# A change to a kernel

A Trainium2 kernel in raw Bass. Each change is traced through the code before it is run; then its result is given, and at the end why.

## The inputs

From the reference program:

~~~python
D_MODEL = 1024
BATCH = 1
SEQ = 256
DEPTH = 1
N_Q_HEADS = 16
N_KV_HEADS = 2
HEAD_DIM = 64
Q_PER_KV = N_Q_HEADS // N_KV_HEADS
WINDOW = 128
BLOCK = 128
ROPE_THETA = 500000.0
ROPE_DIM = HEAD_DIM // 4
ATTN_W = N_Q_HEADS * HEAD_DIM
KV_W = N_KV_HEADS * HEAD_DIM
CONV_CH = D_MODEL
CONV_WIDTH = 31
D_FF = 2816
PLE_DIM = 256
EPS = 1e-6
NEG_INF = -1e30
SPLIT_SIZES = (ATTN_W, KV_W, KV_W, 2 * CONV_CH, 2 * D_MODEL)
D_IN = sum(SPLIT_SIZES)
N_MOD = 9
GLA_HEADS = 4
GLA_DK = D_MODEL // 2
GLA_DV = D_MODEL
GLA_HK = GLA_DK // GLA_HEADS
GLA_HV = GLA_DV // GLA_HEADS
GLA_RANK = 16
GLA_TAU = 16.0
GLA_CHUNK = 64
FOX_HEADS = 16
FOX_HD = D_MODEL // FOX_HEADS
FOX_W = FOX_HEADS * FOX_HD
Q_BLOCK = 128
SPLITS = (GLA_DK, GLA_DK, GLA_DV, GLA_RANK, GLA_DV, FOX_W, FOX_W, FOX_W, FOX_HEADS, D_MODEL, D_MODEL)
IN_COLS = 2 * GLA_DK + 2 * GLA_DV + GLA_RANK + 3 * FOX_W + FOX_HEADS + 2 * D_MODEL
_drawn_inputs = setup_inputs
def setup_inputs(seed=0):
    out = dict(first_inputs(seed))
    for name, value in second_inputs(seed + 1).items():
        if name != "x":
            out[name + "_2"] = value
    return out
def setup_inputs(seed=0):
    import zlib
    import numpy as np
    out = dict(_drawn_inputs(seed))
    spreads = {}
    factors = {'mix_norm': 2.753,
     'q_norm': 8.0,
     'k_norm': 8.0,
     'sinks': 32.934,
     'dw_b': 4.133,
     'conv_ln_g': 3.019,
     'conv_ln_b': 8.0,
     'ffn2_norm': 3.12,
     'ple_gate_norm': 42.515,
     'g_post_2': 12.546,
     'b_a_2': 6.257,
     'b_f_2': 64.0,
     'g_gla_2': 29.6,
     'ple_norm': 6.191,
     'w_pb_2': 4.959}
    for name, (base, spread) in spreads.items():
        noise = np.random.default_rng([zlib.crc32(name.encode()), seed]).standard_normal(out[name].shape)
        drawn = base * np.exp(spread * noise) if base else spread * noise
        out[name] = __import__('jax').numpy.asarray(drawn.astype(out[name].dtype))
    for name, factor in factors.items():
        out[name] = (out[name] * factor).astype(out[name].dtype)
    return out
~~~

## The kernel

This version passes the check below. Parts that the changes do not touch are left out, as marked.

~~~python
from contextlib import ExitStack
import concourse.bass as bass
from concourse import mybir
F32 = mybir.dt.float32
F32R = mybir.dt.float32r
BF16 = mybir.dt.bfloat16
I32 = mybir.dt.int32
ALU = mybir.AluOpType
ACT = mybir.ActivationFunctionType
AX = mybir.AxisListType.X
P = 128
S = 256
T = S // P
D = 1024
KC = D // P
FF = 2816
FC = FF // P
HALF = 256
UPB = FF // HALF
UNIT = 1024
RING = 8
# ... lines 22 to 26 left out
HD = 64
GH = 4
# ... lines 29 to 96 left out
def two_blocks(nc, A, consts, out):
    ctx = ExitStack()
    with ctx:
        at = [nc.sbuf_base + 31 & ~31]
        def place(name, shape, dt=F32, base=None):
            size = 1
            for n in shape[1:]:
                size *= n
            size *= 2 if dt == BF16 else 4
            if base is None:
                base = at[0]
                at[0] += size + 31 & ~31
            return nc.alloc_sbuf_tensor_at(name, shape, dt, offset=base), base, base + (size + 31 & ~31)
        def keep(name, shape, dt=F32):
            return place(name, shape, dt)[0]
        raw, RAW0, e = place("raw", [P, RING, UNIT])
        w_lo, _, _ = place("w_lo", [P, RING, UNIT], F32R, RAW0)
        w_hi = keep("w_hi", [P, RING, UNIT], F32R)
        x = keep("x", [P, T, D])
        a_hi = keep("a_hi", [P, KC, S], F32R)
        a_lo = keep("a_lo", [P, KC, S], F32R)
        b_hi, B0, _ = place("b_hi", [P, KC, S], F32R)
        b_lo = keep("b_lo", [P, KC, S], F32R)
        m_hi, _, _ = place("m_hi", [P, D], F32R, B0)
        m_lo, _, _ = place("m_lo", [P, D], F32R, B0 + 8192)
        GT, GT0, _ = place("GT", [P, 3, D])
# ... lines 123 to 127 left out
        csil = keep("csil", [P, KC])
        gain0 = keep("gain0", [P, KC])
        modA = keep("modA", [P, 3, KC])
        modB = keep("modB", [P, 3, KC])
        gq, GQ0, _ = place("gq", [P, HD])
        scaled_ident, _, _ = place("scaled_ident", [P, P], F32, GQ0)
        gk = keep("gk", [P, HD])
        sinkb = keep("sinkb", [P, NH])
# ... lines 136 to 145 stand in the diff
        nsink = keep("nsink", [P, NH])
        epsb = keep("epsb", [P, 3])
        half_ss = keep("half_ss", [P, 2])
        first_half = keep("first_half", [P, 4])
        root_bias = keep("root_bias", [P, 4])
        kd, KD0, _ = place("kd", [P, GH * S])
        shift, _, _ = place("shift", [P, KC, P], F32, KD0)
        junk, _, _ = place("junk", [P, D], F32, B0 + 12288)
        ys, _, _ = place("ys", [P, 2, 512], F32, KD0)
        ys_lo, _, _ = place("ys_lo", [P, 2, 512], F32R, KD0)
        at[0] += (RAW0 - at[0]) % 256
        ARENA2 = at[0]
        ada, ADA0, _ = place("ada", [P, 3, D])
        acc_m, ACC0, _ = place("acc_m", [P, 2, D])
        brow, BROW0, _ = place("brow", [1, D])
        ft, _, e = place("ft", [P, T, NFT], F32, GT0 + 4 * D)
        ft_lo, _, _ = place("ft_lo", [P, T, NFT], F32R, GT0 + 4 * D)
        ft_hi, _, e = place("ft_hi", [P, T, NFT], F32R, e)
        fw, _, e = place("fw", [96, NFT], F32, e)
        fws, _, e = place("fws", [96, NFT], F32R, e)
        assert e <= GT0 + 12 * D
        spec, _, _ = place("spec", [P, 2, 3, 512], F32, ADA0)
        fi, _, e = place("fi", [P, 3, S], F32, ACC0)
        fi_lo, _, _ = place("fi_lo", [P, 3, S], F32R, ACC0)
        fi_hi, _, e = place("fi_hi", [P, 3, S], F32R, e)
        ytmp, _, e = place("ytmp", [P, 512], F32, e)
        assert e <= BROW0
        ysq, _, _ = place("ysq", [P, 2, 512], F32, ACC0)
        y3, _, _ = place("y3", [M3 + 1, 2, 512], F32, BROW0)
        y3_lo, _, _ = place("y3_lo", [M3 + 1, 2, 512], F32R, BROW0)
        ARENA = at[0] + (RAW0 - at[0]) % 256
        hid_hi, _, e = place("hid_hi", [P, FC, S], F32R, ARENA)
        hid_raw, HR0, _ = place("hid_raw", [P, FC * S], F32, e)
        hid_lo, _, e = place("hid_lo", [P, FC, S], F32R, HR0)
        HB = e
        h, _, _ = place("h", [P, T, D], F32, HB)
        sg, _, e = place("sg", [P, 2, T, HALF], F32, HB)
        hid, _, e = place("hid", [P, 2, T, P], F32, e)
        turned_even, _, END = place("turned_even", [P, 4, 2, P], F32, e)
        turned_odd, _, _ = place("turned_odd", [P, 4, 2, P], F32, KD0)
        assert END <= nc.sbuf_usable_end, (END, nc.sbuf_usable_end)
        prow, _, e = place("prow", [NROW, D], F32, ARENA)
        grow8, _, _ = place("grow8", [KC, P], F32, e)
        csg, _, e = place("csg", [P, 2, T, HALF], F32, ARENA)
        cub, _, e = place("cub", [P, 2, T, HALF], F32, e)
# ... lines 191 to 197 left out
        wraw, _, v = place("wraw", [96, D], F32, U1)
        wst, _, v = place("wst", [96, D], F32R, v)
        assert v <= e
        qkv, Q0, e = place("qkv", [P, T, 1280], F32, e)
        gates, _, e = place("gates", [P, T, 2 * D], F32, e)
        lns, _, e = place("lns", [P, 16], F32, e)
        assert e <= END, (e, END)
        qT, _, _ = place("qT", [P, KC, S], F32, ARENA)
        cf, _, _ = place("cf", [P, KC, S], F32, ARENA)
        qsq, _, e = place("qsq", [P, T, 18, HD], F32, B0)
        rope, _, e = place("rope", [P, T, 4, 18, 8], F32, e)
        assert e <= GT0
        pr, _, e = place("pr", [P, 2, 512], F32, B0)
        pt, _, e = place("pt", [P, 2, 512], F32, e)
        kTz, _, e = place("kTz", [P, 2, 2, S], F32, e)
        kdup, _, e = place("kdup", [P, T, 2, 2, HD], F32, e)
        qs, _, e = place("qs", [P, T, NH], F32, e)
        nqs, _, e = place("nqs", [P, T, NH], F32, e)
        assert e <= GT0
        emb, _, e = place("emb", [P, T, D], F32, ARENA)
        grow, _, _ = place("grow", [P, D], F32, B0 + 4096)
        pin, _, _ = place("pin", [P, T, 256], F32, B0 + 12288)
        va, _, e = place("va", [P, T, D], F32, ARENA2)
        ra, _, e = place("ra", [P, T, D], F32, e)
        gates2, _, _ = place("gates2", [P, T, 2 * D], F32, ARENA2)
        qa, QA0, e = place("qa", [P, GH, S], F32, e)
        ka, _, e = place("ka", [P, GH, S], F32, e)
        ggla, _, e = place("ggla", [P, D], F32, e)
        bc, _, e = place("bc", [P, GH, S], F32, e)
        AT, _, e = place("AT", [P, 3, GH, P], F32, e)
        qb, _, e = place("qb", [AUG, NH, S], F32, e)
        kb, _, e = place("kb", [AUG, NH, S], F32, e)
        vb, _, e = place("vb", [P, T, D], F32, e)
        ga_ss, _, e = place("ga_ss", [P, 5, 8], F32, e)
        assert e <= nc.sbuf_usable_end
        glam, _, _ = place("glam", [P, NGLA, P], F32, GT0)
        zt, _, _ = place("zt", [P, T, 512], F32, B0)
        ya, _, e = place("ya", [P, GH, S], F32, B0 + 4096)
        la, _, e = place("la", [P, GH, S], F32, e)
        assert e <= GT0
        dd, _, e = place("dd", [P, 2, 512], F32, B0)
        gtmp, _, e = place("gtmp", [P, 512], F32, e)
        qk, _, e = place("qk", [P, GH * S], F32, e)
        lf, _, e = place("lf", [P, 3, T, NH], F32, B0 + 12288)
        Frow, _, e = place("Frow", [NH, 2, S], F32, e)
        smT, _, e = place("smT", [32, S], F32, e)
        assert e <= GT0
        pr2, _, e = place("pr2", [P, 2, 512], F32, QA0)
        pt2, _, e = place("pt2", [P, 2, 512], F32, e)
        oat, _, e = place("oat", [P, T, D], F32, e)
        ps = ctx.enter_context(nc.psum_tensor("ps", [P, 8, 512], F32))
        def acc(t, s):
            return ps[:, 2 * t + s, :]
# ... lines 251 to 261 left out
        def behind(t):
            return ps[:, 4 + 2 * t:6 + 2 * t, :].rearrange("p b n -> p (b n)")
# ... lines 264 to 267 left out
        def sem(name):
            if name not in sems:
                sems[name] = ctx.enter_context(nc.semaphore(name))
            return sems[name]
# ... lines 272 to 292 left out
        def ffn_units(wgu, wdn):
            up = [cols_units(wgu, j * HALF, 2 * HALF, FF + j * HALF) for j in range(UPB)]
            return up[0], row_units(wdn)
        ffn = [None] * 4
        ffn[0] = ffn_units(A["ffn1_wgu"][0], A["ffn1_wdown"][0])
# ... lines 298 to 310 left out
        ffn[1] = ffn_units(A["ffn2_wgu"][0], A["ffn2_wdown"][0])
        u_pp = row_units(A["ple_proj"][0])
        u_pg = row_units(A["ple_gate_w"][0])
        ffn[2] = ffn_units(A["w_gu1_2"][0], A["w_dn1_2"][0])
# ... lines 315 to 321 left out
        units.append(([v[:, :, 2048:2064], v[:, :, 6160:6176]], KC, 32))
# ... lines 323 to 325 left out
        u_pa = row_units(A["w_pa_2"][0])
        u_pb = row_units(A["w_pb_2"][0])
        u_wo2 = row_units(A["w_out_2"][0])
# ... lines 329 to 358 stand in the diff
            def __init__(self, part):
                self.part, self.at = part, 0
            def to(self, n):
                while self.at < min(n + LEAD, NU):
                    self.part(self.at)
                    self.at += 1
        NORM = {"f0": 0, "mix": 1, "f1": 2, "gate": 3, "f2": 4, "mix2": 5, "f3": 6}
        TURN = {"f0": 0, "mix": 1, "att": 2, "merge": 3, "f1": 4, "gate": 5, "f2": 6, "mix2": 7, "oa": 8, "att2": 9, "merge2": 10, "f3": 11}
# ... lines 367 to 376 left out
        FFN = ["f0", "f1", "f2", "f3"]
# ... lines 378 to 385 left out
        def pss_at(key, t, half=1):
            return {"f2": 2, "mix2": 6}[key] + 2 * t + half + 1 if key != "f3" else 10 + t + 1
        def ss_at(key, t, half=1):
# ... lines 389 to 393 left out
        def turn_to(key, t, c, n=1):
# ... lines 395 to 416 left out
        GROUPS = [(0, 4 * i, 4, 1) for i in range(4)] + [(1, 2 * i, 2, 2) for i in range(8)]
# ... lines 418 to 421 left out
        def score_bank(i):
            n, h0, nh, nk = GROUPS[i]
            return ps[:, 4, :].rearrange("p (h b k) -> p h b k", h=nh, b=nk)
        def mask_of(i, first):
            n, h0, nh, nk = GROUPS[i]
# ... lines 427 to 436 left out
            return sink_exps(i - 1) - 1
        @block.sync
# ... lines 439 to 449 stand in the diff
                    sp.dma_start(dst[:, :, 0:n // 2], src[0]).then_inc(landed[land_at[u]], 16)
                    sp.dma_start(dst[:, :, n // 2:n], src[1]).then_inc(landed[land_at[u]], 16)
            def gather_hidden(f, m, part, parts):
                n = min(2, UPB - 2 * m)
                if part == 0:
                    sp.wait_ge(sem("blocks_turned"), f * UPB + min(2 * m + 2, UPB))
                dst = gathered(m).rearrange("p (i b n) -> p i b n", i=4, b=n)
                for k in range(16 // parts * part, 16 // parts * (part + 1)):
                    i, q = k // 4, k % 4
                    sp.dma_start(dst[32 * q:32 * q + 32, i], turned(m)[32 * i:32 * i + 32, q, 0:n]).then_inc(sem(f"gathered{m % 2}"), 16)
# ... lines 460 to 482 left out
                    sp.wait_ge(sem("x_ready"), 25 + 2 * t + n)
# ... lines 484 to 486 left out
        def _(pool):
# ... lines 488 to 494 left out
            def tile_hi(key):
                g = MODS[key]
                for c, n in ((0, 1), (1, 1), (2, 2), (4, 2), (6, 2)):
                    pool.wait_ge(sem("shifted"), KC * T * g + c + n)
                    pool.tensor_copy(a_hi[:, c:c + n, 0:P], shift[:, c:c + n, :]).then_inc(sem("first_hi" if c == 0 else "act_hi"), 1)
# ... lines 500 to 554 left out
            tile_hi("f2")
            load_ada(2 * ADA_F + 3, 3 * ADA_F)
            tile_hi("mix2")
            pool.wait_ge(sem("x_ready"), 20)
# ... lines 559 to 565 left out
            tile_hi("f3")
        @block.scalar
        def _(act):
# ... lines 569 to 575 stand in the diff
                if tables[0] >= 1:
                    act.wait_ge(sem("table_used"), tables[0])
                tables[0] += 1
                act.activation(epsb[:, 1:2], epsb[:, 0:1], f).then_inc(sem("table_used"), 1)
            def square_root(key, dst, src, scale):
                act.activation(dst, src, ACT.Sqrt, scale=0.25 * scale, bias=epsb[:, 0:1]).then_inc(sem("sqrt_ready"), 1)
            def post_tile(key, t):
                act.activation(junk[:, :], wide(t), ACT.Square, accum_out=pss[:, t:t + 1]).then_inc(sem("pss_ready"), 1)
                act.wait_ge(sem("pss_ready"), pss_at(key, t))
                square_root(f"{key}_post{t}", rt[:, 1, t:t + 1], pss[:, t:t + 1], 1.0 / D)
            def post_squares(t, half):
                of = first_half[:, t:t + 1] if half == 0 else pss[:, t:t + 1]
                act.activation(junk[:, 512 * half:512 * half + 512], acc(t, half), ACT.Square, accum_out=of).then_inc(sem("pss_ready"), 1)
# ... lines 589 to 592 left out
                    act.wait_ge(sem("x_ready"), 4 * (NORM[key] - 1) + 2 * t + half + 1)
                    act.activation(h[:, t, c], x[:, t, c], ACT.Square, accum_out=of).then_inc(sem("ss_ready"), 1)
# ... lines 595 to 600 left out
                act.wait_ge(sem("x_ready"), 4 * q - 2 + 2 * t)
                act.activation(h[:, t, :], x[:, t, :], ACT.Square, accum_out=ss[:, t:t + 1]).then_inc(sem("ss_ready"), 1)
            def norm_root(key, t):
                act.wait_ge(sem("ss_ready"), ss_at(key, t))
# ... lines 605 to 609 left out
                    act.activation(h[:, t, :], x[:, t, :], ACT.Square, accum_out=ss[:, t:t + 1]).then_inc(sem("ss_ready"), 1)
            def tile_hi(key, t, c0=0, c1=KC):
                n = group(key)
                for c in range(c0, c1, n):
                    act.wait_ge(sem("turned"), 8 * TURN[key] + 4 * t + (c + n) // 2)
                    dst = a_hi[:, c:c + n, t * P:(t + 1) * P]
                    if key in MODS:
                        g = MODS[key]
                        if t == 1:
                            act.wait_ge(sem("act_lo"), 8 * TURN[key] + (c + n) // 2)
                        for k in range(c, c + n):
                            act.activation(shift[:, k, :], turn_to(key, t, k), ACT.Identity, scale=modA[:, g, k:k + 1], bias=modB[:, g, k:k + 1])                               .then_inc(sem("shifted"), 1)
                            if t == 1 and c == 0:
                                act.wait_ge(sem("shifted"), KC * (T * g + t) + k + 1)
                                act.activation(dst[:, k, :], shift[:, k, :], ACT.Copy).then_inc(sem("first_hi" if k == 0 else "act_hi"), 1)
                        if t == 0 or c == 0:
                            continue
                        act.wait_ge(sem("shifted"), KC * (T * g + t) + c + n)
                        i = act.activation(dst, shift[:, c:c + n, :], ACT.Copy)
                    elif key in SCALE_ROW:
                        for k in range(c, c + n):
                            i = act.activation(dst[:, k - c, :], turn_to(key, t, k), ACT.Copy, scale=gain(key, k))
                    else:
                        i = act.activation(dst, turn_to(key, t, c, n).rearrange("p (c n) -> p c n", c=n), ACT.Copy)
                    i.then_inc(sem("act_hi"), n // 2)
# ... lines 635 to 681 left out
            def ffn_part(f):
                up, dn = ffn[f]
                for j in range(UPB):
# ... lines 685 to 695 left out
                    for t in range(T):
                        if j >= 2:
                            act.wait_ge(sem("hid_ready"), f * UPB + j - 1)
                        act.activation(sg[:, j % 2, t, :], acc(t, j % 2)[:, 0:HALF], ACT.Silu,
                                       scale=rstd[:, t:t + 1] if f < 2 else 1.0).then_inc(sem("silu_ready"), 1)
# ... lines 701 to 776 left out
            def weigh(i):
                n, h0, nh, nk = GROUPS[i]
# ... lines 779 to 787 left out
                for q in range(nh):
                    act.activation(pr[:, i % 2, q * L:(q + 1) * L], ps[:, 4, q * L:(q + 1) * L], ACT.Exp, bias=s[:, 1, q:q + 1],
                                   scale=qs[:, n, h0 + q:h0 + q + 1], accum_out=s[:, 2, q:q + 1]).then_inc(sem("a1_exp"), 1)
# ... lines 791 to 865 left out
            for k in range(KC):
# ... lines 867 to 869 left out
                if 2 <= k < 6:
                    act.wait_ge(sem("yn_turned"), k - 1)
                    for c in range(2 * k - 4, 2 * k - 2):
                        g, b = ROW[("conv_ln_g", 0)], ROW[("conv_ln_b", 0)]
                        act.activation(cf[:, c, :], ps[:, LN_BANKS[k - 2], (c % 2) * S:(c % 2 + 1) * S], ACT.Silu,
                                       scale=par[:, c, g:g + 1], bias=par[:, c, b:b + 1]).then_inc(sem("cf_ready"), 1)
                    act.wait_ge(sem("cf_ready"), c + 1)
                    act.activation(b_hi[:, c - 1:c + 1, :], cf[:, c - 1:c + 1, :], ACT.Copy).then_inc(sem("b_hi_ready"), 1)
            act.activation(st[:, 0, 0, 0:T], rstd[:, :], ACT.Sigmoid)
            for half in range(2):
                for t in range(T):
                    v = gates[:, t, D * half:D * half + D]
                    act.activation(v, v, ACT.Sigmoid).then_inc(sem("gates_ready"), 1)
# ... lines 883 to 885 left out
            tile_hi("merge", 0)
            tile_hi("merge", 1)
            w.to(u_wo + KC + 2)
            folded_tiles("f1")
            ffn_part(1)
# ... lines 891 to 899 stand in the diff
            act.wait_ge(sem("first_tile"), FIRST_TILE["emb"])
            for n in range(2):
                c = slice(512 * n, 512 * (n + 1))
                act.activation(h[:, 0, c], ps[:, 4 + n, :], ACT.Sigmoid, scale=rstd[:, 0:1]).then_inc(sem("gate_ready"), 1)
            w.to(u_pg + KC + 1)
            for n in range(2):
                c = slice(512 * n, 512 * (n + 1))
                of = first_half[:, 2:3] if n == 0 else ss[:, 0:1]
# ... lines 908 to 920 stand in the diff
            def between(b):
                if b == 2:
                    act.wait_ge(sem("z_turned"), 1)
                    act.activation(qa[:, :, :].rearrange("p h n -> p (h n)"), ps[:, 4:6, :].rearrange("p b n -> p (b n)"), ACT.Copy)\
# ... lines 925 to 937 left out
            for b in BLOCKS2:
# ... lines 939 to 958 left out
                for t in range(T):
# ... lines 960 to 966 left out
                    elif b in (7, 8, 9, 10):
                        i = act.activation(heads_of(b, t, 0), src[0:HD, :].rearrange("p (h n) -> p h n", n=S), ACT.Copy,
                                           scale=HD ** -0.5 if b < 9 else 1.0)
# ... lines 970 to 1016 left out
            act.wait_ge(sem("first_tile"), FIRST_TILE["f3"])
            post_tile("f3", 0)
            act.wait_ge(sem("first_tile"), FIRST_TILE["f3"] + 1)
            act.activation(junk[:, 0:512], acc(1, 0), ACT.Square, accum_out=half_ss[:, 0:1]).then_inc(sem("ss_ready"), 1)
            act.wait_ge(used, ffn[3][1] + FC)
            act.activation(junk[:, 512:], acc(1, 1), ACT.Square, accum_out=pss[:, 1:2]).then_inc(sem("pss_ready"), 1)
            act.wait_ge(sem("pss_ready"), pss_at("f3", 1))
            act.wait_ge(sem("emb_ready"), T + 1)
            act.activation(rt[:, 1, 1:2], pss[:, 1:2], ACT.Sqrt, scale=0.25 / D, bias=half_ss[:, 1:2]).then_inc(sem("sqrt_ready"), 1)
        @block.vector
        def _(dve):
# ... lines 1028 to 1035 stand in the diff
                steps[0] += 1
                ins.then_inc(sem("dve_step"), 1)
                dve.wait_ge(sem("dve_step"), steps[0])
            def rsqrt(dst, src, scale, tmp, signal=None, count=0):
                v, a = tmp[0], tmp[1]
                then(dve.tensor_scalar(v, src, scale, EPS, ALU.mult, ALU.add))
                then(dve.tensor_scalar(dst.bitcast(I32), v.bitcast(I32), -0.5, 1597463007.0, ALU.mult, ALU.add))
                for n in range(3):
                    then(dve.tensor_tensor(a, dst, dst, ALU.mult))
                    then(dve.scalar_tensor_tensor(a, a, -0.5, v, ALU.mult, ALU.mult))
                    i = dve.scalar_tensor_tensor(dst, a, 1.5, dst, ALU.add, ALU.mult)
                    if n == 2 and signal is not None:
                        i.then_inc(signal, 1)
                        dve.wait_ge(signal, count)
                    else:
                        then(i)
# ... lines 1052 to 1068 left out
            def small(r, n=2):
                return [rt[:, 0, 0:n], rt[:, 1, 0:n]]
# ... lines 1071 to 1095 left out
            def tile_lo(key, t, c0=0, c1=KC):
                n = group(key)
                for c in range(c0, c1, n):
                    dve.wait_ge(sem("act_hi"), 8 * TURN[key] + 4 * t + (c + n) // 2)
                    dst = a_lo[:, c:c + n, t * P:(t + 1) * P]
                    hf = a_hi[:, c:c + n, t * P:(t + 1) * P].bitcast(F32)
                    if key in SCALE_ROW:
                        for k in range(c, c + n):
                            i = dve.scalar_tensor_tensor(dst[:, k - c, :], turn_to(key, t, k), gain(key, k), hf[:, k - c, :], ALU.mult, ALU.subtract)
                    elif key in MODS:
                        i = dve.tensor_tensor(dst, shift[:, c:c + n, :], hf, ALU.subtract)
                    else:
                        i = dve.tensor_tensor(dst, turn_to(key, t, c, n).rearrange("p (c n) -> p c n", c=n), hf, ALU.subtract)
                    i.then_inc(sem("act_lo"), n // 2)
# ... lines 1110 to 1177 left out
            def row_scales(key):
                q = NORM[key]
                dve.wait_ge(sem("ss_ready"), 2 * q + 2)
                rsqrt(rstd[:, :], ss[:, :], 1.0 / D, small(rt), sem("rstd_ready"), q + 1)
            def add_to_x(key, factor, t, end=None):
                if t == 0:
                    dve.wait_ge(sem("first_tile"), FIRST_TILE[key])
                else:
                    dve.wait_ge(used, end)
                for n in range(2):
                    c = slice(512 * n, 512 * (n + 1))
                    dve.scalar_tensor_tensor(x[:, t, c], acc(t, n), factor, x[:, t, c], ALU.mult, ALU.add).then_inc(sem("x_ready"), 1)
            def folded_tiles(prev, key, factor, end, ahead=0):
                add_to_x(prev, factor, 0)
                tile_lo(key, 0, 0, 4)
                add_to_x(prev, factor, 1, end)
# ... lines 1194 to 1200 stand in the diff
                    if units_between and c % 2 == 0 and c > 0:
                        w.to(c // 2 - 2 + c // 4)
                    dve.wait_ge(sem("act_hi"), 8 * k + c // 2 * 2 + 2)
                    src = ps[:, banks(key)[c // 2], (c % 2) * S:(c % 2 + 1) * S]
                    hf = hi[:, c, :].bitcast(F32)
                    if key == "f0":
                        i = dve.scalar_tensor_tensor(lo[:, c, :], src, gain(key, c), hf, ALU.mult, ALU.subtract)
# ... lines 1208 to 1210 left out
            def ffn_part(f):
                up, dn = ffn[f]
                for j in range(UPB):
# ... lines 1214 to 1229 left out
                    for t in range(T):
# ... lines 1231 to 1233 left out
                        dst, gate, up_rows = hid[:, :, t, :], *(b.rearrange("p (c n) -> p c n", n=P) for b in (sg[:, j % 2, t, :], acc(t, j % 2)[:, HALF:]))
# ... lines 1235 to 1322 left out
            def heaviest2(i):
                n, h0, nh, nk = GROUPS[i]
# ... lines 1325 to 1529 left out
            for k in range(KC):
                w.to(u_ap + k + 4)
                if k >= 4:
                    c = 2 * k - 8
                    dve.wait_ge(sem("b_hi_ready"), k - 3)
                    for k in range(c, c + 2):
                        dve.tensor_tensor(b_lo[:, k, :], cf[:, k, :], b_hi[:, k, :].bitcast(F32), ALU.subtract).then_inc(sem("b_ready"), 1)
            w.to(u_cp + 4)
            dve.wait_ge(used, u_cp)
# ... lines 1539 to 1544 left out
            folded_tiles("wo", "f1", 1.0, u_wo + KC)
            ffn_part(1)
            dve.wait_ge(sem("pin_hi"), 1)
# ... lines 1548 to 1591 stand in the diff
            ffn_part(2)
            post_and_norm("f2", "mix2", ffn[2][1] + FC)
            qf, kf, bf = (b_[:, :, :].rearrange("p h n -> p (h n)") for b_ in (qa, ka, bc))
# ... lines 1595 to 1735 left out
            dve.wait_ge(sem("ss_ready"), ss_at("f3", 1) + 1)
            dve.tensor_scalar(half_ss[:, 1:2], half_ss[:, 0:1], 0.25 / D, 0.25 * EPS, ALU.mult, ALU.add).then_inc(sem("emb_ready"), 1)
            gated("f3", 1, 0)
            dve.wait_ge(sem("pss_ready"), pss_at("f3", 1))
            gated("f3", 1, 1)
            a, v, r = rt[:, 1, 1:2], rt[:, 0, 1:2], prs[:, 1:2]
            dve.wait_ge(sem("emb_ready"), T + 1)
            then(dve.scalar_tensor_tensor(v, pss[:, 1:2], 0.25 / D, half_ss[:, 1:2], ALU.mult, ALU.add))
            dve.wait_ge(sem("sqrt_ready"), ROOTS.index("f3_post1") + 1)
            then(dve.reciprocal(r, a))
            then(dve.scalar_tensor_tensor(a, v, r, a, ALU.mult, ALU.add))
            then(dve.reciprocal(r, a))
            post_sum("f3", 1, 0)
            post_sum("f3", 1, 1)
# ... lines 1750 to 1756 stand in the diff
                pe.wait_ge(lo_ready, u + 1)
                for kk in range(nk):
                    kc = k0 + kk
                    if chunks_of is not None:
                        act_ready(chunks_of, kc)
                    if kk == 1 and midway is not None:
# ... lines 1763 to 1768 left out
                i.then_inc(used, 1)
            def standing_unit(u, k0, banks_of):
                _, nk, n = units[u]
# ... lines 1772 to 1794 left out
            def row_half(u, kc, t, last, hi, lo, bank):
                a = [v[:, kc, t * P:(t + 1) * P] for v in (hi, lo)]
                for x_, w_ in ((0, w_hi), (0, w_lo), (1, w_hi)):
                    for n in range(2):
                        i = pe.matmul(ps[:, bank + 2 * t + n, :], a[x_], slot(u, w_, 0, D, 512 * n, 512 * (n + 1)),
                                      start=kc == 0 and x_ == 0 and w_ is w_hi, stop=kc == last and x_ == 1)
                return i
# ... lines 1802 to 1822 left out
            def last_rows(u0, n, hi, lo, bank=0, late=None, halves=False):
                for k in range(n - SKEW, n):
                    pe.wait_ge(lo_ready, u0 + k + 1)
                    i = row_half(u0 + k, k, 0, n - 1, hi, lo, bank)
                i.then_inc(sem("first_tile"), 1)
                if halves:
                    for k in range(n - SKEW, n - 2):
                        row_half(u0 + k, k, 1, n - 1, hi, lo, bank).then_inc(used, 1)
                    for half in range(2):
                        for k in range(n - 2, n):
                            i = row_quarter(u0 + k, k, 1, half, n - 1, hi, lo)
                            if half == 1:
                                i.then_inc(used, 1)
                        if half == 0:
                            i.then_inc(sem("first_tile"), 1)
                    return
                for k in range(n - SKEW, n):
                    if k >= n - 2 and late is not None:
                        late(k - n + 2)
                    row_half(u0 + k, k, 1, n - 1, hi, lo, bank).then_inc(used, 1)
            def tile_ready(key, t, kc):
                n = group(key)
                if key in MODS and kc == 0:
                    pe.wait_ge(sem("first_lo"), T * MODS[key] + t + 1)
                else:
                    pe.wait_ge(sem("act_lo"), 8 * TURN[key] + 4 * t + (kc // n + 1) * n // 2)
            def first_rows(u0, key, src, n, hi, lo, bank=0, all_of=False):
                for t in range(T):
                    for k in range(SKEW):
                        if t == 0 and k == SKEW - 1 and src is not None:
                            turn_tile(key, src, 1)
                        pe.wait_ge(lo_ready, u0 + k + 1)
                        tile_ready(key, t, KC - 1 if all_of else k)
                        i = row_half(u0 + k, k, t, n - 1, hi, lo, bank)
                        if t == T - 1:
                            i.then_inc(used, 1)
            def first_cols(u0, dst, key, src, turn_at, n=4, behind_tile=None):
                for t in range(T):
                    for i in range(n):
                        if t == 0 and i == turn_at:
                            turn_tile(key, src, 1)
                        pe.wait_ge(lo_ready, u0 + i + 1)
                        for kk in range(2):
                            kc = 2 * (i % 4) + kk
                            if i < 4:
                                tile_ready(key, t, kc)
                            to = dst(t, i // 4)
                            a = [v[:, kc, t * P:(t + 1) * P] for v in (a_hi, a_lo)]
                            pe.matmul(to, a[0], slot(u0 + i, w_hi, kk, 512), start=kc == 0, stop=False)
                            pe.matmul(to, a[0], slot(u0 + i, w_lo, kk, 512), start=False, stop=False)
                            ins = pe.matmul(to, a[1], slot(u0 + i, w_hi, kk, 512), start=False, stop=kc == KC - 1)
                        if t == T - 1:
                            ins.then_inc(used, 1)
                    if t == 0 and turn_at == n:
                        turn_tile(key, src, 1)
                    if behind_tile is not None:
                        behind_tile(t)
            def turn_tile(key, src, t, c0=0, c1=KC):
                n = group(key)
                for c in range(c0, c1, n):
                    of = c // 4 + 1
                    if key in SCALE_ROW:
                        pe.wait_ge(sem("x_ready"), 4 * (NORM[key] - 1) + 2 * t + of)
                    else:
                        pe.wait_ge(sem("h_ready"), 4 * MADE[key] + 2 * t + of)
                    if t == 1 and n == 2:
                        pe.wait_ge(sem("act_lo"), 8 * TURN[key] + (c + n) // 2)
                    for k in range(c, c + n):
                        if key in MODS and t == 0:
                            i = pe.matmul(turn_to(key, t, k), x[:, t, k * P:(k + 1) * P], scaled_ident[:, :], start=True, stop=True)
                        else:
                            i = pe.transpose(turn_to(key, t, k), src[:, t, k * P:(k + 1) * P], ident)
                    i.then_inc(sem("turned"), n // 2)
            def busy(n, bank):
                for _ in range(n):
                    pe.matmul(ps[:, bank, :].rearrange("p (h k) -> p h k", k=P), identb[:, :], maskD[:, :].unsqueeze(1).to_broadcast([P, 4, P]),
                              start=True, stop=True, skip_group_check=True)
# ... lines 1900 to 1913 left out
            def ffn_part(f, late=None):
                up, dn = ffn[f]
                for j in range(UPB):
# ... lines 1917 to 1925 stand in the diff
                        if f == 0 and j == 0 and i == 3:
                            pe.wait_ge(sem("prow_landed"), 16 * (4 + len(ONE_ROW)))
# ... lines 1928 to 1930 left out
                        if i == 3:
                            sum_mods(FFN[f], j)
# ... lines 1933 to 1984 left out
            def score_heads2(i):
                n, h0, nh, nk = GROUPS[i]
                L = nk * P
                bank = ps[:, 4, :]
# ... lines 1989 to 2007 left out
            def weighted_values2(i):
                n, h0, nh, nk = GROUPS[i]
# ... lines 2010 to 2017 left out
            def score_heads(i):
                n, h0, nh, nk = GROUPS[i]
                L = nk * P
                bank = ps[:, 4, :]
# ... lines 2022 to 2038 left out
            def weighted_values(i):
                n, h0, nh, nk = GROUPS[i]
# ... lines 2041 to 2197 left out
            for t in range(T):
                pe.wait_ge(sem("x_ready"), 4 * (NORM["gate"] - 1) + 2 * t + 2)
                for k in range(2):
                    pe.wait_ge(lo_ready, u_pp + k + 1)
                    i = row_half(u_pp + k, k, t, 1, b_hi, b_lo, 0)
                    if t == T - 1:
# ... lines 2204 to 2215 stand in the diff
            turn_tile("mix2", h, 0)
            def gla_scores(i):
                if i >= 1:
# ... lines 2219 to 2383 left out
~~~

## The check

Each version is built for the chip and then run in the instruction-level simulator with its race detector on. The run must end, and the outputs must be finite and agree with the reference within bounds. A version can fail by a data race, a semaphore race, a deadlock, NaN or inf, wrong values, a read of memory that it has not written, or a refusal by the build. The simulator fills memory that was never written with NaN and refuses most reads of bytes that still belong to an earlier tile.

## Change 1, to the kernel above

~~~diff
--- before.py
+++ after.py
@@ -136,10 +136,8 @@
         bfb = keep("bfb", [P, NH])
         baT = keep("baT", [P, GH])
         wa2 = keep("wa2", [16, 512])
-        ss = keep("ss", [P, 2])
-        rstd = keep("rstd", [P, 2])
-        pss = keep("pss", [P, 2])
-        prs = keep("prs", [P, 2])
+        sums, SUMS0, _ = place("sums", [P, 4, 8])
+        ss, rstd, pss, prs = (place(name, [P, 2], F32, SUMS0 + 32 * k)[0] for k, name in enumerate(("ss", "rstd", "pss", "prs")))
         rt = keep("rt", [P, 3, 36])
         rs36 = keep("rs36", [P, 36])
         st = keep("st", [P, 4, 6, 4])
@@ -329,30 +327,42 @@
         ffn[3] = ffn_units(A["w_gu2_2"][0], A["w_dn2_2"][0])
         NU = len(units)
         EXTRA = 6
-        held = range(u_wo2, u_wo2 + EXTRA)
-        home, freed_by, last_user = [], [], [None] * RING
+        own = {u_pg + 2: 0, u_pg + 3: 1}
+        own.update({u_wo2 + k: 2 + k for k in range(EXTRA)})
+        home, freed_by, last_user, turn_of = [], [], [None] * RING, 0
         for u in range(NU):
-            if u in held:
-                home.append(RING + u - u_wo2)
+            if u in own:
+                home.append(None)
                 freed_by.append(None)
             else:
-                r = (u - (EXTRA if u >= u_wo2 else 0)) % RING
+                r = turn_of % RING
+                turn_of += 1
                 home.append(r)
                 freed_by.append(last_user[r])
                 last_user[r] = u
-        raw2, _, e = place("raw2", [P, EXTRA, UNIT], F32, QA0)
-        w_lo2, _, _ = place("w_lo2", [P, EXTRA, UNIT], F32R, QA0)
-        w_hi2, _, e = place("w_hi2", [P, EXTRA, UNIT], F32R, e)
+        raw_own, lo_own, hi_own = [], [], []
+        at_own = [ARENA + 8 * S * 4, HR0 + 8 * S * 4] + [QA0 + 8 * D * k for k in range(EXTRA)]
+        for k, base in enumerate(at_own):
+            raw_own.append(place(f"raw_own{k}", [P, UNIT], F32, base)[0])
+            v, _, e = place(f"lo_own{k}", [P, UNIT], F32R, base)
+            lo_own.append(v)
+            v, _, e = place(f"hi_own{k}", [P, UNIT], F32R, e)
+            hi_own.append(v)
         assert e <= HB
         def room(u, ring, extra):
-            return extra[:, u - u_wo2] if u in held else ring[:, home[u]]
+            return extra[own[u]] if u in own else ring[:, home[u]]
         count = [0] * (RING + EXTRA // 2)
         need, land_at = [], []
         for u in range(NU):
-            which = RING + (u - u_wo2) // 2 if u in held else home[u]
+            if u in own:
+                which = RING + (own[u] if own[u] < 2 else (own[u] - 2) // 2)
+            else:
+                which = home[u]
             count[which] += 16 * len(units[u][0])
-            need.append(32 if u in held else count[which])
+            need.append(count[which])
             land_at.append(which)
+        for k in range(0, EXTRA, 2):
+            need[u_wo2 + k] = need[u_wo2 + k + 1]
         landed = [sem(f"raw_landed{r}") for r in range(RING + EXTRA // 2)]
         hi_ready, lo_ready, used = sem("w_hi_ready"), sem("w_lo_ready"), sem("unit_used")
         class Stream:
@@ -439,11 +449,13 @@
         def _(sp):
             def load_unit(u):
                 src, nk, n = units[u]
+                if u == u_pg + 2:
+                    sp.wait_ge(used, ffn[1][1] + 18)
                 if u == u_wo2:
                     sp.wait_ge(used, u_pa + 3)
                 if freed_by[u] is not None:
                     sp.wait_ge(used, freed_by[u] + 1)
-                dst = room(u, raw, raw2)[:, 0:nk * n].rearrange("p (c n) -> p c n", c=nk)
+                dst = room(u, raw, raw_own)[:, 0:nk * n].rearrange("p (c n) -> p c n", c=nk)
                 if len(src) == 1:
                     sp.dma_start(dst, src[0]).then_inc(landed[land_at[u]], 16)
                 else:
@@ -569,7 +581,7 @@
             def hi_part(u):
                 _, nk, n = units[u]
                 act.wait_ge(landed[land_at[u]], need[u])
-                act.activation(room(u, w_hi, w_hi2)[:, 0:nk * n], room(u, raw, raw2)[:, 0:nk * n], ACT.Copy).then_inc(hi_ready, 1)
+                act.activation(room(u, w_hi, hi_own)[:, 0:nk * n], room(u, raw, raw_own)[:, 0:nk * n], ACT.Copy).then_inc(hi_ready, 1)
             w = Stream(hi_part)
             tables = [0]
             def load_table(f):
@@ -891,9 +903,10 @@
             act.wait_ge(sem("pin_turned"), 1)
             act.activation(b_hi[:, 0:2, :].rearrange("p c n -> p (c n)"), ps[:, 4, :], ACT.Copy).then_inc(sem("pin_hi"), 1)
             folded_tiles("gate", ahead=u_pg + 2)
-            w.to(u_pg + 6)
+            act.wait_ge(used, u_pp + 2)
             for t in range(T):
                 act.activation(emb[:, t, :], wide(t), ACT.Square, accum_out=pss[:, t:t + 1]).then_inc(sem("pss_ready"), 1)
+            w.to(u_pg + 6)
             act.wait_ge(sem("rstd_ready"), NORM["gate"] + 1)
             act.activation(st[:, 0, 0, 0:T], rstd[:, :], ACT.Sigmoid)
             w.to(u_pg + KC)
@@ -908,13 +921,17 @@
                 act.wait_ge(sem("x_ready"), 13 + n)
                 act.activation(h[:, 0, c], x[:, 0, c], ACT.Square, accum_out=of).then_inc(sem("ss_ready"), 1)
             w.to(u_pg + KC + 2)
+            tile_hi("f2", 0)
             act.wait_ge(used, u_pg + KC)
-            act.activation(h[:, 1, :], behind(1), ACT.Sigmoid, scale=rstd[:, 1:2]).then_inc(sem("gate_ready"), 1)
-            tile_hi("f2", 0)
+            for n in range(2):
+                c = slice(512 * n, 512 * (n + 1))
+                act.activation(h[:, 1, c], acc(1, n), ACT.Sigmoid, scale=rstd[:, 1:2]).then_inc(sem("gate_ready"), 1)
             load_table(ACT.Sqrt)
+            w.to(u_pg + KC + 3)
             norm_tile("f2", 1)
             norm_root("f2", 1)
             load_table(ACT.Silu)
+            w.to(u_pg + KC + 4)
             tile_hi("f2", 1)
             ffn_part(2)
             post_and_norm("f2", "mix2", ffn[2][1] + FC)
@@ -1028,8 +1045,8 @@
             def lo_part(u):
                 _, nk, n = units[u]
                 dve.wait_ge(hi_ready, u + 1)
-                dve.tensor_tensor(room(u, w_lo, w_lo2)[:, 0:nk * n], room(u, raw, raw2)[:, 0:nk * n],
-                                  room(u, w_hi, w_hi2)[:, 0:nk * n].bitcast(F32), ALU.subtract).then_inc(lo_ready, 1)
+                dve.tensor_tensor(room(u, w_lo, lo_own)[:, 0:nk * n], room(u, raw, raw_own)[:, 0:nk * n],
+                                  room(u, w_hi, hi_own)[:, 0:nk * n].bitcast(F32), ALU.subtract).then_inc(lo_ready, 1)
             w = Stream(lo_part)
             steps = [0]
             def then(ins):
@@ -1194,7 +1211,8 @@
                 tile_lo(key, 0, 4)
                 w.to(ahead)
                 tile_lo(key, 1)
-                row_scales(key)
+                if key != "gate":
+                    row_scales(key)
             def turned_lo(key, hi=a_hi, lo=a_lo, units_between=False, cs=range(KC)):
                 k = TURN[key]
                 for c in cs:
@@ -1548,44 +1566,40 @@
             dve.tensor_tensor(b_lo[:, 0:2, :].rearrange("p c n -> p (c n)"), ps[:, 4, :],
                               b_hi[:, 0:2, :].rearrange("p c n -> p (c n)").bitcast(F32), ALU.subtract).then_inc(sem("pin_lo"), 1)
             folded_tiles("f1", "gate", 0.5, ffn[1][1] + FC, ahead=u_pg + 2)
+            dve.wait_ge(sem("ss_ready"), 2 * NORM["gate"] + 2)
+            dve.wait_ge(sem("pss_ready"), 2)
+            rsqrt(sums[:, 1:4:2, 0:2], sums[:, 0:4:2, 0:2], 1.0 / D, [rt[:, k, 0:4].rearrange("p (a b) -> p a b", b=2) for k in range(2)],
+                  sem("rstd_ready"), NORM["gate"] + 1)
             w.to(u_pg + 6)
-            dve.wait_ge(sem("pss_ready"), 2)
             dve.wait_ge(sem("grow_landed"), 16)
-            rsqrt(prs[:, :], pss[:, :], 1.0 / D, small(rt))
-            for t in range(T):
+            for t in (1, 0):
                 dve.scalar_tensor_tensor(emb[:, t, :], wide(t), prs[:, t:t + 1], grow[:, :], ALU.mult, ALU.mult).then_inc(sem("emb_ready"), 1)
-            w.to(u_pg + KC)
             dve.wait_ge(sem("emb_ready"), T)
-            def gate_emb(t):
-                dve.wait_ge(sem("gate_ready"), t + 2)
-                then(dve.tensor_tensor(h[:, t, :], h[:, t, :], emb[:, t, :], ALU.mult))
-            def emb_sum(t, n):
-                c = slice(512 * n, 512 * (n + 1))
-                dve.tensor_tensor(x[:, t, c], x[:, t, c], h[:, t, c], ALU.add).then_inc(sem("x_ready"), 1)
-            for n in range(2):
-                c = slice(512 * n, 512 * (n + 1))
-                dve.wait_ge(sem("gate_ready"), n + 1)
-                then(dve.tensor_tensor(h[:, 0, c], h[:, 0, c], emb[:, 0, c], ALU.mult))
-                dve.tensor_tensor(x[:, 0, c], x[:, 0, c], h[:, 0, c], ALU.add).then_inc(sem("x_ready"), 1)
+            def gate_sum(t):
+                for n in range(2):
+                    c = slice(512 * n, 512 * (n + 1))
+                    dve.wait_ge(sem("gate_ready"), 2 * t + n + 1)
+                    then(dve.tensor_tensor(h[:, t, c], h[:, t, c], emb[:, t, c], ALU.mult))
+                    dve.tensor_tensor(x[:, t, c], x[:, t, c], h[:, t, c], ALU.add).then_inc(sem("x_ready"), 1)
+            gate_sum(0)
+            w.to(u_pg + KC - 1)
             dve.wait_ge(sem("ss_ready"), ss_at("f2", 0, 0))
             then(dve.tensor_scalar(root_bias[:, 2:3], first_half[:, 2:3], 1.0 / D, EPS, ALU.mult, ALU.add))
-            w.to(u_pg + KC + 1)
             dve.wait_ge(sem("ss_ready"), ss_at("f2", 0))
             then(dve.scalar_tensor_tensor(rt[:, 0, 0:1], ss[:, 0:1], 1.0 / D, root_bias[:, 2:3], ALU.mult, ALU.add))
             factor = row_root(rstd[:, 0:1], rt[:, 0, 0:1], rt[:, 1, 0:1])
             dve.wait_ge(sem("x_ready"), 14)
             scaled_turn("f2", factor)
-            gate_emb(1)
+            w.to(u_pg + KC + 2)
             chunk_lo("f2", 0, 0)
             chunk_lo("f2", 0, 1)
-            emb_sum(1, 0)
-            tile_lo("f2", 0, 2, 4)
-            emb_sum(1, 1)
-            w.to(u_pg + KC + 2)
-            tile_lo("f2", 0, 4)
+            tile_lo("f2", 0, 2)
+            gate_sum(1)
+            w.to(u_pg + KC + 3)
             tile_root("f2", 1)
             dve.wait_ge(sem("x_ready"), 16)
             normalise("f2", 1)
+            w.to(u_pg + KC + 4)
             chunk_lo("f2", 1, 0)
             chunk_lo("f2", 1, 1)
             tile_lo("f2", 1, 2)
@@ -1750,7 +1764,7 @@
         @block.tensor
         def _(pe):
             def slot(u, buf, kk, n, c0=0, c1=None):
-                a = room(u, buf, w_hi2 if buf is w_hi else w_lo2)[:, kk * n:(kk + 1) * n]
+                a = room(u, buf, hi_own if buf is w_hi else lo_own)[:, kk * n:(kk + 1) * n]
                 return a[:, c0:c1 if c1 is not None else n]
             def col_unit(u, k0, dst, hi=a_hi, lo=a_lo, midway=None, chunks_of=None):
                 _, nk, n = units[u]
@@ -1917,9 +1931,9 @@
                     if j >= 2:
                         pe.wait_ge(sem("hid_ready"), f * UPB + j - 1)
                     if j == 0 and f > 0:
-                        first_cols(up, acc, FFN[f], x if f == 1 else h, (0, 2, 3, 5)[f], 6 if f == 3 else 4)
+                        first_cols(up, acc, FFN[f], x if f == 1 else h, 2 if f == 1 else 5, 4 if f == 1 else 6)
                         continue
-                    for i in range(2 if f == 3 and j == 1 else 0, 4):
+                    for i in range(2 if f >= 2 and j == 1 else 0, 4):
                         if f == 0 and j == 0 and i in (1, 2):
                             turn("f0", x, (i + 1,))
                         col_unit(up + 4 * j + i, 2 * i, lambda t: acc(t, j % 2), chunks_of=FFN[f] if j == 0 else None)
@@ -2204,12 +2218,19 @@
                         i.then_inc(used, 1)
                 if t == 0:
                     turn_tile("gate", x, 1)
-            first_rows(u_pg, "gate", None, KC, a_hi, a_lo, bank=4, all_of=True)
-            last_rows(u_pg, KC, a_hi, a_lo, bank=4)
-            pe.wait_ge(sem("emb_ready"), T)
-            busy(6, 0)
-            pe.wait_ge(sem("gate_ready"), T + 1)
-            turn_tile("f2", h, 0)
+            tile_ready("gate", 0, KC - 1)
+            for k in range(KC):
+                pe.wait_ge(lo_ready, u_pg + k + 1)
+                i = row_half(u_pg + k, k, 0, KC - 1, a_hi, a_lo, 4)
+            i.then_inc(sem("first_tile"), 1)
+            pe.wait_ge(sem("emb_ready"), 1)
+            for k in range(KC):
+                tile_ready("gate", 1, k)
+                if k == KC - 2:
+                    pe.wait_ge(sem("emb_ready"), T)
+                    pe.wait_ge(sem("gate_ready"), T)
+                    turn_tile("f2", h, 0)
+                row_half(u_pg + k, k, 1, KC - 1, a_hi, a_lo, 0).then_inc(used, 1)
             ffn_part(2)
             pe.wait_ge(sem("mod_taken"), 9)
             busy(4, 7)
~~~

### Trace

**1. The diff in order.**
- `sums` [P,4,8] replaces four `keep` tiles. `ss, rstd, pss, prs` sit at SUMS0 + 0, 32, 64, 96.
- `own` holds u_pg+2, u_pg+3 and six u_wo2 units. `home`, `freed_by`, `need` and `land_at` are recomputed, and `raw_own/lo_own/hi_own` are placed.
- SP gains `wait_ge(used, ffn[1][1] + 18)`. `hi_part`, `lo_part` and `slot` use the new lists.
- ACT: the squares of `wide(t)` wait `used >= u_pp + 2` and move ahead of `w.to(u_pg + 6)`. `tile_hi("f2", 0)` moves up, and the tile 1 sigmoid reads `acc(1, n)` in halves.
- DVE: one rsqrt covers ss and pss, emb order is (1, 0), and `gate_sum` and the stream calls move.
- PE: gate tile 0 goes to banks 4,5 and tile 1 to banks 2,3, with the f2 turn inside tile 1. f2 takes six first units. `busy(6, 0)` goes.

**2. Sums.** Four 8-byte tiles padded to 32 bytes made 128 bytes; `[P, 4, 8]` F32 is also 128. `sums[:, 0:4:2, 0:2]` picks rows 0 and 2 (ss, pss); `1:4:2` picks rows 1 and 3 (rstd, prs). The temporaries are 2x2 views of four floats of `rt`. All operands are fp32 in SBUF, all start on partition 0, and shapes agree. DVE waits `ss_ready` 8 and `pss_ready` 2, so all four inputs are written. The last instruction raises `rstd_ready` to 4, the value ACT awaits.

**3. Own slots 0 and 1 in SBUF.** Slot 0 is ARENA+8192 to +16384, slot 1 HR0+8192 to +16384. These are chunks 8 to 15 of `hid_hi` and `hid_lo`, at 1024 bytes each. `emb` ends at ARENA+8192, so it only touches. Do ffn[1]'s down matmuls still read those chunks? `used >= dn+18` means unit dn+17 finished for both tiles, since `used` rises only on tile 1, and chunk k belongs to unit dn+k. Chunks 0 to 17 are dead. ffn[2] rewrites them after PE has passed u_pg.

**4. Own slots 2 to 7.** The old raw area was QA0 to +24576, hi up to +49152. The end is unchanged, 6 × 8192, so the assert keeps its value. Raw now lands at QA0+8192k, last at +40960 to +45056, under `qb` (+22528 to +38912) and `kb` (+38912 to +55296). Could a DMA arrive while scores read kb? The old raw area covered all of `oat` (+8192 to +16384) under the same `used >= u_pa + 3`. `oat` is the result of those scores, so once its last read is past, the scores are too. Its printed readers are left out, but this dependency follows from the dataflow.

**5. Landing semaphores.** u_pg+2 uses index 8 with need 16; u_pg+3 uses 9 with need 16. The u_wo2 pairs use 8, 9 and 10: counts reach 48, 48 and 32, and the loop gives both units of a pair the odd one's value. The Trainium skill's DMA page warns that two DMAs in flight on one semaphore can satisfy a partial count; here both members await the full pair total. The later pair is issued after `used >= u_pa+3`, well after ACT's wait for 16. The count is sound.

**6. Ring order.** u_pp, u_pp+1, u_pg, u_pg+1 are freed by dn+14 to dn+17; the added SP wait needs the same dn+18 count. u_pg+4 to +7 are freed by dn+18 to dn+21. ffn[2] up0 to up3 are freed by u_pp, u_pp+1, u_pg, u_pg+1, and up4 to up7 by u_pg+4 to +7. No forward dependency arises.

**7. LEAD.** Its value is left out. PE now needs `lo_ready` u_pg+8 for tile 0, while DVE has called only `w.to(u_pg + 6)` before `gate_sum(0)` waits `gate_ready` 1. That needs LEAD >= 2; with 1 it would hang. In `turned_lo`, `w.to(c // 2 - 2 + c // 4)` is called with -1 at c = 2, useful only for LEAD >= 2. The old f2 path ran `w.to(u_pg + KC + 2)` for four first units, which fits exactly 2; the new +4 for six fits too. The value 2 is inferred, not printed.

**8. The wait cycle, with LEAD 2.** ACT `w.to(u_pg + KC)` reaches up1, freed by u_pp+1. After `gate_ready` 2, `w.to(u_pg + KC + 1)` needs up2, freed by u_pg. PE's second pass gives that after `emb_ready` 1. `w.to(u_pg + KC + 2)` needs u_pg+1. PE stops at k = 6 for `emb_ready` T, `gate_ready` 2 and h_ready. DVE reaches `scaled_turn` after lo of up0, whose hi ACT made. ACT then meets `turned` in `tile_hi("f2", 0)`, PE finishes k = 6, 7, and `used >= u_pg+8` opens. No cycle.

**9. PSUM banks.** emb_ready 1 now means `wide(1)` is read by DVE, and pss_ready 2 came before it, so writing banks 2,3 is free. DVE still reads banks 0,1: disjoint. The f2 turn's banks are left out. The old `first_cols` wrote bank 0, then bank 2, while turns were being taken, which points to banks 4 to 7. Banks 4,5 are read out at gate_ready 2. Banks 6,7 last held gate turns at most, closed by `tile_ready("gate", 1, 6)`, which covers chunks 6 and 7. The open groups in 2,3 would then not be touched.

**10. a_hi overlap.** Pool writes `a_hi[:, c:c + n, 0:P]` while PE reads `a_hi[:, kc, P:2P]` for k = 6, 7. Columns differ, and all tile 0 gate matmuls precede the turn; the skill's TensorE page says matmuls complete in program order. DVE's `a_lo` writes behave likewise.

**11. First f2 columns.** t = 0 writes bank 0, then bank 1 for i = 4. The tile 1 sigmoid reads banks 2,3, written again only at t = 1. Before that, `turn_tile(.., 1)` at i = 5 waits h_ready from `normalise("f2", 1)`, after `gate_sum(1)` and gate_ready 4. Lo of up4 comes before normalise, up5 after it, as PE asks. With j = 1, i starts at 2, so units up4 and up5 are not repeated, and their kc 0 to 3 are already in acc(t, 1).

**12. Removed waits.** `gate_ready` T+1 protected tile 1 in banks 6,7, which gate no longer uses. `emb_ready` T is kept at k = 6, before bank 0 is reused. The emb squares now have an explicit `used >= u_pp + 2`; DVE overwrites emb after pss_ready 2. x_ready still counts 13 to 16, and first_tile still rises once.

**13. Weighing.** No fault follows from the printed lines. The riskiest access is the f2 turn inside open gate groups, closed by the `gate_ready` T and `emb_ready` T waits with the inferred banks. The next is the tighter stream, which rests on LEAD being 2. The forecast is a pass.

Verdict before the run: it passes the check (chance of passing: 77 in 100).

### Result

The version read memory that it had not written, or went out of bounds.

~~~text
RuntimeError: Attempt to read data for sbuf tensor sums_76 (id: 33) accessed memory that's potentially conflicting with
  - ss_77 (line 109, 
~~~

## Trying a fix

The message, cut after "line 109,", says that a read through `sums_76` (id 33) met bytes conflicting with `ss_77`. The change allocates `sums` and then lays four further tensors over it with `place(name, [P, 2], F32, SUMS0 + 32 * k)`. ACT writes the sums of squares through `ss` and `pss`; the combined `rsqrt` reads the same bytes as `sums[:, 0:4:2, 0:2]`, though they belong to `ss`. Step 2 checked addresses and waits, but not the owner. The reverse slip follows: `rsqrt` writes `sums[:, 1:4:2, 0:2]`, which readers take through `rstd` and `prs`. To keep the combined `rsqrt` as written, a repair must have each value read through the tensor that wrote it. Making the four names views of `sums` cures both directions and keeps the combined `rsqrt`; altering its operands alone would not allow one strided operand.

~~~diff
--- before.py
+++ after.py
@@ -137,6 +137,6 @@
         baT = keep("baT", [P, GH])
         wa2 = keep("wa2", [16, 512])
-        sums, SUMS0, _ = place("sums", [P, 4, 8])
-        ss, rstd, pss, prs = (place(name, [P, 2], F32, SUMS0 + 32 * k)[0] for k, name in enumerate(("ss", "rstd", "pss", "prs")))
+        sums = keep("sums", [P, 4, 8])
+        ss, rstd, pss, prs = (sums[:, k, 0:2] for k in range(4))
         rt = keep("rt", [P, 3, 36])
         rs36 = keep("rs36", [P, 36])
~~~

All reads and writes of the four pairs now go through `sums`, so no byte has a second owner. Addresses and the 128-byte total stay the same. Slicing a view again is already done with `dst[:, k - c, :]` and `acc(t, j % 2)[:, 0:HALF]`; a left-out use that needs a tensor rather than a view is the new risk. The larger one is a fault in the reordered gate and f2 code, which the stopped run may have hidden. A pass is likely. Chance of passing: 77 in 100.

The patched version passed the check.

The run confirms that one tensor with four views ends the refusal, and that no later fault of the reordered gate and f2 code was hidden behind it. Addresses, instructions and waits are unchanged, so the patch quiets the ownership check while the program does the same as before; it was not run on a chip. It adds no order and gives up no part of the change. The reordering hunks passed together, and none was tested alone.

## Why change 1 failed

The deciding rule is the checker's, and the message shows it: for most reads, bytes must be read through the tensor that owns them, even where another name has the same address. Before the change each of the four tiles came from its own `keep` and was written and read under that one name.

Nothing in the computation was wrong. Row k of the views starts at 8 × 4 × k = 32k bytes, where the separate tiles already stood. On a chip (not run) the operand is a start address with steps, as the Trainium skill's SBUF page has it, and the values are in place and awaited by `ss_ready` 8 and `pss_ready` 2, so only the checker objects.

The trace in hindsight. Step 2 went wrong. It says "DVE waits `ss_ready` 8 and `pss_ready` 2, so all four inputs are written", which settles the bytes and the time but not the name. It assumed that a write through `ss` counts as a write of `sums`.

The printed helper was the clue: `place` ends in `nc.alloc_sbuf_tensor_at(name, ...)`, a new tensor at each call. The other overlays, as far as their uses are printed, such as `raw` and `w_lo` in `lo_part`, write and read each value through one name. That contrast was available.

Step 13's "No fault follows from the printed lines" falls with it. The counts in steps 3 to 5, recounted, hold: chunks 8 to 15, `kb` at +38912 to +55296, and landing counts 48, 48 and 32. The patched version keeps the stream and bank changes traced in steps 6 to 11, and it passed with them.

To carry over. When a change lays a wider tensor over several small ones so that one instruction can take them together, check that each value is read through the allocation that wrote it; views of one tensor meet this, separate allocations at the same offset do not.
